# A change to a kernel

A Trainium2 kernel in raw Bass. Each change is traced through the code before it is run; then its result is given, and at the end why.

## The inputs

From the reference program:

~~~python
D_MODEL = 1024
BATCH = 1
SEQ = 1024
DEPTH = 1
D_MIX = D_MODEL
SSM_WIDTH = D_MIX // 2
SSM_GROUP = 16
SSM_GROUPS = SSM_WIDTH // SSM_GROUP
SSM_STATE = 64
MLA_HEADS = 4
QK_NOPE = 128
QK_ROPE = 64
QK_DIM = QK_NOPE + QK_ROPE
V_HEAD = 128
MLA_WIDTH = MLA_HEADS * V_HEAD
Q_LORA = 256
KV_LORA = 128
PLE_DIM = 256
ROPE_THETA = 10000.0
Q_BLOCK = 128
LN_EPS = 1e-5
RMS_EPS = 1e-6
DT_MIN = 1e-3
DT_MAX = 1e-1
MAX_POS_OFFSET = 4096
DEEPNORM_ALPHA = (2 * DEPTH) ** 0.25
DEEPNORM_BETA = (8 * DEPTH) ** -0.25
IN_SPLITS = (SSM_WIDTH, SSM_WIDTH, Q_LORA, KV_LORA, QK_ROPE, MLA_WIDTH)
D_IN = sum(IN_SPLITS)
IN_SPLIT_POINTS = tuple(int(v) for v in np.cumsum(IN_SPLITS)[:-1])
GRID_W = 64
HEAD_DIM = 64
N_HEADS_DIL = 8
N_HEADS_NA = 8
WIDTH_DIL = N_HEADS_DIL * HEAD_DIM
WIDTH_NA = N_HEADS_NA * HEAD_DIM
DIL_PATTERNS = ((128, 1), (512, 4), (2048, 16))
QUERY_BLOCK = 64
NA_ROWS_MAX = 8
NA_COLS = 16
T5_BUCKETS = 32
T5_MAX_DISTANCE = 1024
D_FF = 2816
CONV_WIDTH = 3
def setup_inputs(seed=0):
    out = dict(first_inputs(seed))
    for name, value in second_inputs(seed + 1).items():
        if name != "x":
            out[name + "_2"] = value
    return out
def setup_inputs(seed=0):
    import zlib
    import numpy as np
    out = dict(_drawn_inputs(seed))
    spreads = {}
    factors = {'a_re': 64.0,
     'a_im': 64.0,
     'log_dt': 64.0,
     'b_re': 64.0,
     'b_im': 64.0,
     'c_re': 64.0,
     'c_im': 64.0,
     'b_glu': 8.0,
     'q_norm_g': 8.0,
     'kv_norm_g': 8.0,
     'g_mix_2': 8.0,
     'g_ffn_2': 3.758,
     'conv_b_2': 8.0,
     'g_final_2': 2.704}
    for name, (base, spread) in spreads.items():
        noise = np.random.default_rng([zlib.crc32(name.encode()), seed]).standard_normal(out[name].shape)
        drawn = base * np.exp(spread * noise) if base else spread * noise
        out[name] = __import__('jax').numpy.asarray(drawn.astype(out[name].dtype))
    for name, factor in factors.items():
        out[name] = (out[name] * factor).astype(out[name].dtype)
    return out
~~~

## The kernel

This version passes the check below. Parts that the changes do not touch are left out, as marked.

~~~python
import math
from contextlib import ExitStack
import numpy as np
import concourse.bass as bass
from concourse import mybir
F32 = mybir.dt.float32
I32 = mybir.dt.int32
F32R = mybir.dt.float32r
ALU = mybir.AluOpType
ACT = mybir.ActivationFunctionType
P = 128
SEQ = 1024
# ... lines 13 to 15 left out
PAGE = 1024
# ... lines 17 to 21 left out
GROUPS, GC, STATE = 32, 16, 64
PAIRS = GROUPS // 2
# ... lines 24 to 28 left out
N_UP = 22
# ... lines 30 to 43 left out
def program(nc, t, out):
    with ExitStack() as ctx:
        sems = {}
        def S(name):
            if name not in sems:
                sems[name] = ctx.enter_context(nc.semaphore(name))
            return sems[name]
# ... lines 51 to 53 left out
        def cols(a, b, parts=P):
            if b <= FRONT * PAGE:
                return front[0:parts, a:b]
            return back[0:parts, a - FRONT * PAGE:b - FRONT * PAGE]
# ... lines 58 to 60 left out
        ps = ctx.enter_context(nc.psum_tensor("ps", [P, 8, BANK], F32))
        def sb(name, cols, dt=F32):
            return ctx.enter_context(nc.sbuf_tensor(f"sb_{name}", [P, cols], dt))
        def page(a, n=1, off=0):
            return cols(a * PAGE + off, (a + n) * PAGE + off)
# ... lines 66 to 73 left out
        eps = sb("eps", 2)
# ... lines 75 to 80 left out
        ones_q = sb("ones_q", P)
        ones_kv = sb("ones_kv", P)
        ada_raw = sb("ada_raw", 48)
        pick = sb("pick", P)
# ... lines 85 to 91 left out
        XN = pages(4, FT)
        XS = pages(12, 4)
        SS = page(12, 4).rearrange("p (i q n) -> p i q n", i=2, q=PAIRS)
# ... lines 95 to 102 left out
        UU = page(28, 4).rearrange("p (g n) -> p g n", g=GROUPS)
# ... lines 104 to 106 left out
        TM = page(36, 4).rearrange("p (g n) -> p g n", g=GROUPS)
        CP = cols(40 * PAGE, 40 * PAGE + 2 * PAIRS * 144).rearrange("p (i q n) -> p i q n", i=2, q=PAIRS)
# ... lines 109 to 116 left out
        COS, SIN = page(48), page(49)
# ... lines 118 to 213 left out
        DVE_STEP = {n: i + 1 for i, n in enumerate((
# ... lines 215 to 278 left out
        def attention_dve(dve, A, bufs, items, per_turn, turns, scale, before):
            SBUF, PTB = bufs
            n, step, used = len(items), 0, 0
            for what in steps_of(items, per_turn, turns):
# ... lines 283 to 295 left out
                if i < n:
                    bias, w = items[i][1:3]
# ... lines 298 to 324 left out
        def attention_act(act, A, bufs, items, scale):
            SBUF, PTB = bufs
            n = len(items)
            for i in range(n + LAG):
                if i < n:
# ... lines 330 to 333 left out
                    act.activation(SBUF[i % NSB][:, 0:w], SBUF[i % NSB][:, 0:w], ACT.Exp,
                                   bias=stat[:, 4 + i % 4:5 + i % 4], scale=scale,
# ... lines 336 to 611 left out
        def tiles_to(N, k):
            names = list(NORMS)
            return sum(NORMS[x] for x in names[:names.index(N)]) + k
        def norms_to(N):
            return list(NORMS).index(N) + 1
# ... lines 617 to 621 left out
        def sum_tiles(pe, bank, ones_, x, start, stop):
            for j in range(4):
                mm = pe.matmul(ps[32 * j:32 * j + 32, bank, 0:256], ones_[:, 0:32], x[:, 256 * j:256 * j + 256],
                               start=start, stop=stop)
            return mm
        def spread_tiles(pe, x, bank=4):
# ... lines 628 to 631 left out
        def norm_pe(pe, N, kts, src, ones_, centered, T, ready=None, parts=FT):
# ... lines 633 to 640 left out
                pe.wait_ge(S("norm_square"), tiles_to(N, k + 1))
                sum_tiles(pe, 2, ones_, T[k % 2], k == 0, k == kts - 1).then_inc(S("norm_square_used"), 1)
            pe.wait_ge(S("norm_rstd"), norms_to(N))
            spread_tiles(pe, T[2][:, 256:512]).then_inc(S("norm_spread"), 1)
# ... lines 645 to 668 left out
                sum_tiles(pe, 0, ones[:], T[k % 2], False, k == FT - 1).then_inc(S("norm_square_used"), 1)
            pe.wait_ge(S("norm_rstd"), norms_to(N))
            spread_tiles(pe, T[2][:, 256:512]).then_inc(S("norm_spread"), 1)
# ... lines 672 to 680 left out
        def final_sum_pe(pe, h):
            pe.wait_ge(S("tile_added"), added_to("final", 3))
            pe.wait_ge(S("x4_ready"), 5 if h == 0 else 8)
            for m in range(-1, 4):
                if m >= 0:
                    pe.wait_ge(S("norm_square"), final_squares(h, m))
# ... lines 687 to 690 left out
            mm.then_inc(S("norm_square_used"), 1)
        def final_spread_pe(pe, h):
            pe.wait_ge(S("norm_rstd"), norms_to("final") + h)
# ... lines 694 to 697 left out
            mm.then_inc(S("norm_spread"), 1)
        def final_square_act(act, h, m):
            act.wait_ge(S("x4_ready"), 4 + 4 * h + m + 1)
            if h:
                act.wait_ge(S("norm_square_used"), final_summed(0))
            act.activation(FINAL_SQUARES[m], half_of(X4[:, 4 + m, :], h), ACT.Square).then_inc(S("norm_square"), 1)
        def final_root_act(act, h):
            act.wait_ge(S("norm_square_used"), final_summed(h))
            at = slice(64 * h, 64 * h + 64)
            act.activation(FINAL_STD[at, 0:256], ps[at, FINAL_SUM[h], 0:256], ACT.Sqrt, bias=eps[at, 1:2])\
                .then_inc(S("norm_std"), 1)
# ... lines 709 to 713 left out
        def final_rstd_dve(dve, h):
            dve.wait_ge(S("norm_std"), norms_to("final") + h)
            at = slice(64 * h, 64 * h + 64)
            dve.reciprocal(FINAL_STD[at, 0:256], FINAL_STD[at, 0:256]).then_inc(S("norm_rstd"), 1)
        def final_scale_dve(dve, h, k):
            dve.wait_ge(S("norm_spread"), norms_to("final") + h)
            x = half_of(X4[:, k, :], h).rearrange("p (j t) -> p j t", j=2)
            dve.scalar_tensor_tensor(x, x, V("g_final", k), FINAL_SPREAD[h], ALU.mult, ALU.mult)\
                .then_inc(S("norm_ready"), 1)
        def root_act(act, N, T, epscol):
            act.wait_ge(S("norm_square_used"), summed_to(N, FT - 1))
            act.activation(T[2][:, 256:512], ps[:, 0, 0:256], ACT.Sqrt, bias=eps[:, epscol:epscol + 1])\
                .then_inc(S("norm_std"), 1)
        def squares_act(act, N, kts, src, epscol, centered, T):
            for k in range(kts):
                if centered:
                    act.wait_ge(S("norm_centred"), centred_to(N, k + 1))
                if k >= 2:
                    act.wait_ge(S("norm_square_used"), tiles_to(N, k - 1))
                act.activation(T[k % 2], src(k), ACT.Square).then_inc(S("norm_square"), 1)
            act.wait_ge(S("norm_square_used"), tiles_to(N, kts))
            act.activation(T[2][:, 256:512], ps[:, 2, 0:256], ACT.Sqrt, bias=eps[:, epscol:epscol + 1])\
                .then_inc(S("norm_std"), 1)
        def norm_act(act, N, kts, src, dst, gain, bias, epscol, centered, T):
            squares_act(act, N, kts, src, epscol, centered, T)
            for k in range(kts):
                act.wait_ge(S("norm_scaled"), tiles_to(N, k + 1))
                if bias is None:
                    act.activation(dst(k), dst(k), ACT.Copy, scale=gain(k)).then_inc(S("norm_ready"), 1)
                else:
                    act.activation(dst(k), dst(k), ACT.Identity, scale=gain(k), bias=bias(k))\
                        .then_inc(S("norm_ready"), 1)
        def norm_dve(dve, N, kts, src, dst, centered, T):
            rstd_dve(dve, N, kts, src, centered, T)
            for k in range(kts):
                dve.tensor_tensor(quarters(dst(k)), quarters(src(k)), SPREAD, ALU.mult).then_inc(S("norm_scaled"), 1)
        def rstd_dve(dve, N, kts, src, centered, T, between=None):
# ... lines 751 to 759 left out
            dve.wait_ge(S("norm_std"), norms_to(N))
            dve.reciprocal(T[2][:, 256:512], T[2][:, 256:512]).then_inc(S("norm_rstd"), 1)
            dve.wait_ge(S("norm_spread"), norms_to(N))
# ... lines 763 to 768 left out
                   ("m", 6), ("l", 5), ("m", 7), ("l", 6), ("l", 7)]
        MIX_ACT = ["root", ("y", 0), "dist", "copy", ("y", 1), ("h", 0), ("y", 2), ("h", 1), ("y", 3), ("h", 2), ("y", 4),
                   ("h", 3), ("y", 5), ("h", 4), ("y", 6), ("h", 5), ("y", 7), ("h", 6), ("h", 7)]
        def scaled_to(what):
            return tiles_to("ln_1", 0) + [x for x in MIX_DVE if x[0] in "zm" and x[1:] != "ean"].index(what) + 1
        def y_ready(k, what="y"):
# ... lines 775 to 813 stand in the diff
                dve.tensor_tensor(x, x, LATENT, ALU.mult).then_inc(S("norm_scaled"), 1)
        TEMPS_1 = (page(24), page(25), page(26))
        PP_BANK = (4, 5, 6, 7, 0, 1, 4, 5, 0, 1, 2, 0, 1, 2, 3, 2)
        def pp_half(pe, s):
            m, nt = divmod(s, 2)
            for kt in range(2):
# ... lines 820 to 823 left out
        def embed_pe(pe):
# ... lines 825 to 830 left out
            sum_tiles(pe, 3, ones[:], X_SUM, True, False)
            pe.wait_ge(S("landed3"), 16)
            sum_tiles(pe, 3, ones[:], XN[:, 6, :], False, False)
            sum_tiles(pe, 3, ones[:], XN[:, 7, :], False, True).then_inc(S("norm_mean"), 1)
# ... lines 835 to 840 left out
            for k in range(FT):
                if k == 2:
                    pp_half(pe, 10)
                pe.wait_ge(S("norm_square"), k + 1)
                sum_tiles(pe, 3, ones[:], TEMPS_1[k % 2], k == 0, k == FT - 1).then_inc(S("norm_square_used"), 1)
            pe.wait_ge(S("pp_free"), 4)
            pp_half(pe, 11)
            pe.wait_ge(S("norm_rstd"), 1)
            spread_tiles(pe, TEMPS_1[2][:, 256:512]).then_inc(S("norm_spread"), 1)
# ... lines 850 to 852 left out
            pe.wait_ge(S("norm_std"), 1)
# ... lines 854 to 856 left out
        def embed_act(act):
# ... lines 858 to 868 left out
            for k in range(FT):
                act.wait_ge(S("norm_centred"), k + 1)
                if k >= 2:
                    act.wait_ge(S("norm_square_used"), k - 1)
                act.activation(TEMPS_1[k % 2], XN[:, k, :], ACT.Square).then_inc(S("norm_square"), 1)
            projected(8, 2, 4)
            act.wait_ge(S("norm_square_used"), FT)
            act.activation(TEMPS_1[2][:, 256:512], ps[:, 3, 0:256], ACT.Sqrt, bias=eps[:, 0:1]).then_inc(S("norm_std"), 1)
# ... lines 877 to 879 left out
            for k in range(FT):
                act.wait_ge(S("norm_scaled"), k + 1)
                act.activation(XN[:, k, :], XN[:, k, :], ACT.Identity, scale=V("ln_emb_g", k), bias=V("ln_emb_b", k))\
                    .then_inc(S("norm_ready"), 1)
# ... lines 884 to 887 left out
        def embed_dve(dve, link):
# ... lines 889 to 901 left out
                    .then_inc(S("norm_centred"), 1)
            dve.wait_ge(S("norm_std"), 1)
            dve.reciprocal(TEMPS_1[2][:, 256:512], TEMPS_1[2][:, 256:512]).then_inc(S("norm_rstd"), 1)
            dve.wait_ge(S("norm_spread"), 1)
            for k in range(FT):
# ... lines 907 to 913 stand in the diff
        B_WOUT = 37
        B_WPG = B_WOUT + 16
        B_V1 = B_WPG + 16
        B_QK1 = B_V1 + 4
        B_V2 = B_QK1 + 16
# ... lines 919 to 927 left out
        class Blocks:
            def __init__(self, base, first, order, tile0, sum0, dve, dve0, act, act0):
                self.base, self.first, self.order = base, first, order
                self.at = {x: i for i, x in enumerate(self.order)}
                self.tiles, self.sums, self.paired = tile0 + 2 * first, sum0, base == B_WOUT2
                self.dve = {x: dve0 + i + 1 for i, x in enumerate(dve)}
                self.act = {x: act0 + i + 1 for i, x in enumerate(act)}
# ... lines 935 to 1010 left out
        def _(sp):
# ... lines 1012 to 1143 left out
            for h in range(2):
                for k in range(FT):
                    sp.wait_ge(S("norm_ready"), tiles_to("final", 8 * h + k + 1))
# ... lines 1147 to 1155 left out
        def _(pool):
            def ada_sum(a):
# ... lines 1158 to 1163 left out
                for s, w in enumerate((512, 256)):
# ... lines 1165 to 1168 left out
            pool.memset(TM, 0.0).then_inc(S("pool_step"), 1)
            pool.wait_ge(S("act_step"), ACT_STEP["c_ready"])
            for a in range(8):
                ada_sum(a)
            pool.wait_ge(S("dve_step"), DVE_STEP["tables_built"])
            pool.wait_ge(S("x_in_dram"), 16)
            for a in range(8, 15):
                for s in range(2 * (a - 8), min(2 * (a - 7), STEP)):
                    pool.dma_start(UU[s * GC:(s + 1) * GC, :, :],
                                   x_dram.rearrange("(g c) t -> c g t", c=GC)[:, :, s * CHUNKS:(s + 1) * CHUNKS])\
                        .then_inc(S("u_landed"), 16)
                if a == 12:
                    pool.wait_ge(S("pool_step"), POOL_STEP["tm_zero"])
                    pool.wait_ge(S("dve_step"), DVE_STEP["g_skip"])
                    for s in range(STEP):
                        pool.dma_start(TM[s * GC:(s + 1) * GC, :, s * GC:P], GSB[0:GC, :, 0:P - s * GC])\
                            .then_inc(S("tm_landed"), 16)
                ada_sum(a)
# ... lines 1187 to 1197 stand in the diff
                pool.dma_start(y_dram.rearrange("(g c) t -> c g t", c=GC)[:, :, s * CHUNKS:(s + 1) * CHUNKS],
                               UU[s * GC:(s + 1) * GC, :, :]).then_inc(S("y_in_dram"), 16)
            pool.wait_ge(S("y_in_dram"), 16 * STEP)
            pool.dma_start(YF, y_dram.rearrange("(k p) t -> p k t", p=P)).then_inc(S("yf_landed"), 16)
            pool.memset(zero[:], 0.0).then_inc(S("pool_step"), 1)
            pool.wait_ge(S("pool_step"), POOL_STEP["zero"])
            pool.wait_ge(S("glu_used"), 4)
            for k in range(4):
                pool.tensor_tensor(MH[k], GS[:, k, :], zero[:, 0:1].to_broadcast((P, PAGE)), ALU.add)\
# ... lines 1207 to 1210 left out
            def split(b, i=0, per=0):
                n, more = nth(b), KINDS[b - B_WOUT:b - B_WOUT + per].count("split")
                pool.wait_ge(S(f"w_landed{b % RING}"), i * (16 * per // RING) + 16 * (b // RING + 1))
                if (n >= 2 or per) and b < B_DOWN:
                    if 0 <= b - B_MERGE - 2 * N_GATES < 2:
                        pool.wait_ge(S("tile_done"), GATES.all_done() - 4 + 2 * (b - B_MERGE - 2 * N_GATES))
                    elif B_UP <= b < B_UP + 2:
                        pool.wait_ge(S("tile_done"), OUT.all_done() - 1 + b - B_UP)
                    elif b == B_UP + 2:
                        pool.wait_ge(S("up_low_used"), 1)
                    elif b == B_UP + 3:
                        pass
                    elif not B_WPG + 6 <= b < B_V1:
                        pool.wait_ge(S("w_used"), i * more + (B_WOUT + whole(b) - (2 if b == B_WPG + 4 else 1)))
                elif B_DOWN <= b < B_DOWN + 2:
                    pool.wait_ge(S("tile_done"), UP.all_done() - 4 + 2 * (b - B_DOWN))
                elif b == B_DOWN + N_UP - 1:
                    pool.wait_ge(S("ffn_split"), N_UP + 8)
                elif b >= B_DOWN + 2:
# ... lines 1230 to 1233 left out
                elif B_UP <= b < B_UP + 4:
                    high, low = w_parts_up(b - B_UP)
                elif b < B_DOWN + N_UP - 1:
# ... lines 1237 to 1239 left out
                if not (B_WPG + 6 <= b < B_V1 or b == B_UP + 3):
                    pool.tensor_tensor(high, raw, zero[:, 0:1].to_broadcast((P, PAGE)), ALU.add)\
# ... lines 1242 to 1337 left out
        def _(act):
# ... lines 1339 to 1341 left out
            act.activation(csilu[:], VV("c"), ACT.Silu).then_inc(S("act_step"), 1)
            act.activation(sm(3), sm(2), ACT.Exp).then_inc(S("act_step"), 1)
            act.wait_ge(S("dve_step"), DVE_STEP["dt_are"])
            act.activation(sm(6), sm(4), ACT.Exp).then_inc(S("act_step"), 1)
            act.wait_ge(S("dve_step"), DVE_STEP["theta_reduced"])
            act.activation(sm(7), sm(5), ACT.Sin).then_inc(S("act_step"), 1)
            act.activation(sm(8), sm(5), ACT.Sin, scale=0.5).then_inc(S("act_step"), 1)
            act.wait_ge(S("eps_set"), 2)
            act.activation(stat[:, 0:1], eps[:, 0:1], ACT.Sqrt)
# ... lines 1351 to 1353 left out
            act.dma_start(dsk[0:GC, :], t["dsk"]).then_inc(S("consts_landed"), 16)
            act.dma_start(rope_c[:], t["rope_c"]).then_inc(S("consts_landed"), 16)
            embed_act(act)
            def z(tile, dst, func):
                act.wait_ge(S("z_tile"), tile + 1)
# ... lines 1359 to 1362 left out
                act.activation(dst, src, func).then_inc(S("z_free"), 1)
            def ada_read(a0, n):
                act.wait_ge(S("raw_used" if a0 else "w_used"), ada_given(a0 + n - 1))
                act.activation(ada_raw[:, a0:a0 + n], ps[:, 4, 0:n], ACT.Copy, scale=float(D)).then_inc(S("ada_read"), 1)
# ... lines 1367 to 1369 left out
            act.wait_ge(S("z_free"), 4)
# ... lines 1371 to 1374 left out
            for x in range(8):
                act.wait_ge(S("ssm_ps"), x + 1)
                act.activation(PW[:, 2 * x:2 * x + 2, :, :].rearrange("p q i n -> p (q i n)"),
                               ps[:, 5 + x % 2, :], ACT.Copy).then_inc(S("ssm_ps_read"), 1)
            for x in range(8, 16):
                r, odd = (x - 8) // 2, x % 2
                act.wait_ge(S("ssm_ps"), x + 1)
                act.activation(GSB[0:GC, 8 * r + odd:8 * r + 8:2, :],
                               ps[0:GC, 5 + x % 2, :].rearrange("p (g n) -> p g n", g=4), ACT.Copy)\
# ... lines 1384 to 1419 stand in the diff
            ada_read(0, 16)
            for kt in range(8):
                act.wait_ge(S("kv_tile"), 4 + kt + 1)
                act.activation(VT[:, kt, :], ps[:, kt % 4, :], ACT.Copy).then_inc(S("kv_free"), 1)
            act.wait_ge(S("y_in_dram"), 16 * STEP)
# ... lines 1425 to 1430 left out
            for m in range(4):
# ... lines 1432 to 1434 left out
                act.activation(page(20 + m % 2), two(2 * (m % 2)), ACT.Sigmoid, bias=V("b_glu", m))\
                    .then_inc(S("glu_sig"), 1)
            act.activation(na_sum[:, 0:1], eps[:, 0:1], ACT.Exp)
# ... lines 1438 to 1446 left out
            def pg_high(m):
                b = B_WPG + 2 * m
                act.wait_ge(S(f"w_landed{b % RING}"), 16 * (b // RING + 1))
                act.wait_ge(S("w_used"), B_WOUT + whole(b) - (2 if m < 5 else 1))
# ... lines 1451 to 1458 left out
            act.activation(stat[:, 0:1], eps[:, 0:1], ACT.Sqrt)
            squares_act(act, "ln_1", FT, lambda k: X2[:, k, :], 0, True, TEMPS_3)
            act.wait_ge(S("norm_scaled"), scaled_to(("z", 0)))
# ... lines 1462 to 1465 left out
            def biased(k):
                act.wait_ge(S("norm_scaled"), scaled_to(("z", k)))
                act.activation(HV[:, k, :], X2[:, k, :], ACT.Identity, bias=V("ln_b", k)).then_inc(S("norm_ready"), 1)
            def root_mix():
                act.wait_ge(S("mean_square"), 1)
                act.activation(TEMPS_3[2][:, 512:768], TEMPS_3[2][:, 512:768], ACT.Sqrt, bias=eps[:, 1:2])\
                    .then_inc(S("norm_std"), 1)
# ... lines 1473 to 1481 left out
            def mixed_high(k):
                act.wait_ge(S("norm_scaled"), scaled_to(("m", k)))
                act.activation(HH[k], X2[:, k, :], ACT.Identity, scale=gains[:, k:k + 1], bias=ada[:, k:k + 1])\
                    .then_inc(S("norm_ready"), 1)
# ... lines 1486 to 1490 left out
            for what in MIX_ACT:
# ... lines 1492 to 1495 left out
                elif what == "copy":
                    act.wait_ge(S("norm_spread"), norms_to("rms_mix"))
# ... lines 1498 to 1501 left out
            def qk_tiles(A, a0):
                for m in range(8):
                    act.wait_ge(S(f"{A}_qk_tile"), m + 1)
                    src = two(2 * (m % 2))
                    if m < 4 and A == "na":
                        act.activation(QN2[:, m, :].rearrange("p (m r c) -> p m r c", m=8, c=8), by_tile(src),
                                       ACT.Copy, scale=HD ** -0.5).then_inc(S("na_qk_free"), 1)
                    elif m < 4:
                        act.activation(DQ[:, m, :].rearrange("p (b r j) -> p b r j", b=8, r=4),
                                       src.rearrange("p (b j r) -> p b r j", b=8, r=4),
                                       ACT.Copy, scale=HD ** -0.5).then_inc(S("dil_qk_free"), 1)
# ... lines 1513 to 1646 left out
                act.wait_ge(S("norm_scaled"), tiles_to("rms_ffn", k + 1))
                act.activation(HH[k], HV2[:, k, :], ACT.Identity, scale=gains[:, 8 + k:9 + k], bias=ada[:, 24 + k:25 + k])\
                    .then_inc(S("h_high"), 1)
            for k in range(FT):
                act.activation(HV2[:, k, :], HV2[:, k, :], ACT.Identity, scale=gains[:, 8 + k:9 + k],
                               bias=ada[:, 24 + k:25 + k]).then_inc(S("norm_ready"), 1)
# ... lines 1653 to 1664 left out
            def centre(n, half, src):
                if n > 0:
                    act.wait_ge(S("ffn_ready"), n)
                act.activation(UPB[:, half, :], src, ACT.Identity, scale=one(conv, n + (2 + half) * N_UP),
                               bias=one(conv, n + (6 + half) * N_UP)).then_inc(S("block_act"), 1)
# ... lines 1670 to 1759 left out
        def _(dve):
# ... lines 1761 to 1792 left out
            dve.tensor_tensor(sm(4), sm(3), sm(0), ALU.mult).then_inc(S("dve_step"), 1)
            tt(sm(5), sm(3), sm(1), ALU.mult)
            reduce_angle(sm(5), sm(9))
            dve.sem_inc(S("dve_step"), 1)
            embed_dve(dve, link)
            dve.wait_ge(S("act_step"), ACT_STEP["sin_ready"])
            dve.wait_ge(S("act_step"), ACT_STEP["mag_ready"])
# ... lines 1800 to 1852 left out
            dve.sem_inc(S("dve_step"), 1)
            kre, kim = (sm(x).unsqueeze(2).to_broadcast((P, PAIRS, GC)) for x in (11, 12))
# ... lines 1855 to 1857 left out
            Q0, Q1 = by_step(CP[:, 0], 9), by_step(CP[:, 1], 9)
            tc = cols(28 * PAGE, 28 * PAGE + PAIRS * 144).rearrange("p (q s c) -> p q s c", q=PAIRS, c=GC)
# ... lines 1860 to 1866 left out
            dve.sem_inc(S("dve_step"), 1)
# ... lines 1868 to 1881 left out
            dve.sem_inc(S("dve_step"), 1)
            dve.wait_ge(S("ssm_ps_read"), 16)
            dve.wait_ge(S("consts_landed"), 64)
            dve.wait_ge(S("consts_landed"), 64)
            dg = cols(_bc, _bc + GROUPS * GC, GC).rearrange("p (g c) -> p g c", g=GROUPS)
            tt(dg, ident[0:GC, 0:GC].unsqueeze(1).to_broadcast((GC, GROUPS, GC)),
               dsk[0:GC, :].unsqueeze(2).to_broadcast((GC, GROUPS, GC)), ALU.mult)
            tt(GSB[0:GC, :, 0:GC], GSB[0:GC, :, 0:GC], dg, ALU.add)
            dve.sem_inc(S("dve_step"), 1)
# ... lines 1891 to 1896 stand in the diff
            tt(S0, S0, E0, ALU.mult)
            tt(S0, S0, T2, ALU.add)
            tt(T2, S1, E0, ALU.mult)
            tt(T2, T2, T1, ALU.subtract)
            for q in range(PAIRS):
                decay = sm(6)[:, q:q + 1].to_broadcast((P, CHUNKS))
                dve.tensor_tensor_scan(T1[:, q, :], decay, S0[:, q, :], 0.0, ALU.mult, ALU.add)\
                    .then_inc(S("scanned"), 1)
# ... lines 1905 to 1910 stand in the diff
            tt(S0[:, :, 1:], S1[:, :, n1], E1[:, :, n1], ALU.mult)
            tt(S0[:, :, 1:], T2[:, :, n1], S0[:, :, 1:], ALU.subtract)
            tt(T2[:, :, n1], S1[:, :, n1], E0[:, :, n1], ALU.mult)
            tt(S1[:, :, 1:], T2[:, :, n1], T1[:, :, n1], ALU.add)
# ... lines 1915 to 1920 stand in the diff
            dve.wait_ge(S("consts_landed"), 64)
            link(dve.tensor_scalar(COS, COS, rope_c[:, 0:1], None, ALU.mult))
            reduce_angle(COS, SIN)
            dve.sem_inc(S("dve_step"), 1)
            dve.wait_ge(S("act_step"), ACT_STEP["rope_sin"])
# ... lines 1926 to 1934 stand in the diff
            dve.wait_ge(S("kr_landed"), 64)
            dve.wait_ge(S("ssm_ps"), 32)
            tt(KROT, page(46), COS, ALU.mult)
            tt(page(46), page(47), SIN, ALU.mult)
            tt(KROT, KROT, page(46), ALU.add)
            for m in range(2):
                dve.wait_ge(S("qr_tile"), m + 1)
                for i in range(2):
                    h = slice(64 * i, 64 * i + 64)
                    tt(QR[h, 2 * m + i, :], two(4 * m)[h, :], COS[h, :], ALU.mult)
                tt(page(46), two(4 * m + 2), SIN, ALU.mult)
                dve.sem_inc(S("qr_free"), 1)
                for i in range(2):
                    h = slice(64 * i, 64 * i + 64)
                    tt(QR[h, 2 * m + i, :], QR[h, 2 * m + i, :], page(46)[h, :], ALU.add)
            dve.sem_inc(S("dve_step"), 1)
# ... lines 1951 to 1961 left out
            def last_gated(i):
                if i == 1:
                    gated(3)
                elif i == 2:
# ... lines 1966 to 2010 left out
            dve.wait_ge(S("norm_std"), norms_to("ln_1"))
            dve.reciprocal(rstd, rstd).then_inc(S("norm_rstd"), 1)
            dve.wait_ge(S("norm_rstd"), norms_to("ln_1"))
            tt(square, ps[:, 3, 0:256], rstd, ALU.mult)
            link(dve.tensor_copy(B_MEAN, ps[:, 3, 256:257]))
            def mean_square():
                dve.wait_ge(S("norm_square_used"), tiles_to("rms_mix", FT))
# ... lines 2018 to 2021 left out
            def rstd_mix():
                dve.wait_ge(S("norm_std"), norms_to("rms_mix"))
                dve.reciprocal(square, square).then_inc(S("norm_rstd"), 1)
# ... lines 2025 to 2035 left out
                dve.tensor_tensor(X2[:, k, :], HV[:, k, :], RSTD_MIX, ALU.mult).then_inc(S("norm_scaled"), 1)
# ... lines 2037 to 2222 left out
            low(H_FFN, lambda k: HV2[:, k, :], lambda k: dve.wait_ge(S("norm_ready"), tiles_to("rms_ffn", k + 1)))
# ... lines 2224 to 2315 left out
        def _(pe):
            def block_landed(b, q=None):
                pe.wait_ge(S(f"w_landed{b % RING}"), 16 * (b // RING + 1) if q is None else q * 16 + 16)
            def tile(bank, slot, rhs, kts=FT, at=0, start=True, stop=True, k0=0, step=P, give_back=False, ready=None,
                     between=None):
                for k in range(kts):
# ... lines 2322 to 2325 left out
                    for nt in range(2):
# ... lines 2327 to 2329 left out
                        if give_back and k == 0 and nt == 0:
                            mm.then_inc(S("w_used"), 1)
# ... lines 2332 to 2345 left out
            def products(bank, w_high, w_low, high, low, give_back=None, ready=None, between=None, step=None, columns={}):
                for k in range(FT):
# ... lines 2348 to 2353 left out
                    for n, (w_, x_) in enumerate(((w_high, high), (w_high, low), (w_low, high))):
# ... lines 2355 to 2366 left out
            def with_ada(tiles, base, a0, done, free, rhs, ready=None):
                for m in range(*tiles):
                    b = base + 2 * m
                    block_landed(b)
                    if m >= 2:
                        pe.wait_ge(S(free), m - 1)
                    tile(2 * (m % 2), b % RING, rhs, ready=ready if m == 0 else None, give_back=m > 0,
                         between=(lambda: ada_column(a0 + m - 1, "w_used")) if m else None).then_inc(S(done), 1)
            pe.wait_ge(S("ones_set"), 1)
            embed_pe(pe)
            pe.wait_ge(S("act_step"), ACT_STEP["c_ready"])
            pe.wait_ge(S("pp_free"), 7)
            xn = lambda k: XN[:, k, :]
            with_ada((0, 8), 0, 0, "z_tile", "z_free", xn,
                     lambda k: pe.wait_ge(S("norm_ready"), tiles_to("ln_emb", k + 1)))
            pe.wait_ge(S("dve_step"), DVE_STEP["w_table"])
            pe.wait_ge(S("consts_landed"), 64)
            for x in range(8):
                if x >= 2:
                    pe.wait_ge(S("ssm_ps_read"), x - 1)
# ... lines 2387 to 2389 left out
                mm.then_inc(S("ssm_ps"), 1)
            pe.wait_ge(S("dve_step"), DVE_STEP["cp_table"])
            for x in range(8, 16):
                pe.wait_ge(S("ssm_ps_read"), x - 1)
                r, odd = (x - 8) // 2, x % 2
                h = slice(64 * odd, 64 * odd + 64)
                for j in range(4):
                    q = 4 * r + j
                    for i in range(2):
                        mm = pe.matmul(ps[0:GC, 5 + x % 2, j * P:(j + 1) * P], KB[h, i, q, :],
# ... lines 2400 to 2405 stand in the diff
                q4, i = (x - 16) // 2, x % 2
                for j in range(4):
                    q = 4 * q4 + j
                    for g2 in range(2):
                        mm = pe.matmul(ps[64 * g2:64 * g2 + 64, 5 + x % 2, j * P:(j + 1) * P],
# ... lines 2411 to 2445 stand in the diff
                if m == 0:
                    ada_column(15, "w_used")
            for kt in range(8):
                if kt == 0:
                    pe.wait_ge(S("kv_free"), 4)
                if kt >= 4:
# ... lines 2452 to 2455 left out
            pe.sem_inc(S("w_used"), 1)
            pe.wait_ge(S("norm_ready"), tiles_to("q_norm", 2))
# ... lines 2458 to 2465 left out
            pe.sem_inc(S("w_used"), 1)
            block_landed(B_UQ + 1)
            pe.wait_ge(S("q_free"), 4)
            for m in range(2):
                if m == 1:
                    pe.wait_ge(S("ada_read"), 1)
                    pe.wait_ge(S("ssm_ps_read"), 32)
# ... lines 2473 to 2476 left out
            pe.sem_inc(S("w_used"), 1)
            pe.wait_ge(S("yg_ready"), 4)
            pe.wait_ge(S("qr_free"), 1)
            for m in range(4):
# ... lines 2481 to 2486 left out
                if m % 2:
                    pe.wait_ge(S("glu_tile"), m + 1)
                    pe.sem_inc(S("w_used"), 1)
            pe.wait_ge(S("dve_step"), DVE_STEP["rotary_ready"])
# ... lines 2491 to 2518 left out
            for k in range(FT):
                pe.wait_ge(S("u_split"), k + 1)
                for m in range(2):
                    for nt in range(2):
                        mm = pe.matmul(ps[:, 2 * m + nt, :], w_parts_1(B_WPG + 2 * m)[0][:, k * P:(k + 1) * P],
                                       UL[k][:, nt * BANK:(nt + 1) * BANK], start=False, stop=k == FT - 1)
                        if k == FT - 1 and m and nt == 0:
                            mm.then_inc(S("w_used"), 1)
# ... lines 2527 to 2542 left out
                pe.wait_ge(S("norm_square"), tiles_to("ln_1", k + 1))
                sum_tiles(pe, 2, ones[:], TEMPS_3[k % 2], k == 0, k == FT - 1)
                sum_tiles(pe, 3, SUM_G2[:, k, :], TEMPS_3[k % 2], k == 0, k == FT - 1).then_inc(S("norm_square_used"), 1)
# ... lines 2546 to 2548 left out
                    spread_tiles(pe, TEMPS_3[2][:, 256:512]).then_inc(S("norm_spread"), 1)
                sum_tiles(pe, 1, SUM_GB[:, k, :], X2[:, k, :], k == 0, k == FT - 1).then_inc(S("norm_square_used"), 1)
# ... lines 2551 to 2558 left out
            spread_tiles(pe, TEMPS_3[2][:, 512:768], 0).then_inc(S("norm_spread"), 1)
# ... lines 2560 to 2583 left out
                    tile3(2 * (m % 2), n % 2, "w_used" if m else None,
                          between=(lambda: ada_column(a0 + m - 1, "raw_used")) if m else None)\
# ... lines 2586 to 2626 left out
                pe.sem_inc(S("w_used"), 1)
# ... lines 2628 to 2646 left out
            def block_products(X, inputs, free):
                for s, (n, p) in enumerate(X.order):
# ... lines 2649 to 2665 left out
                    for k in range(4):
                        high, low = block_input(X, p, k)
                        for q, (at, x) in enumerate(((0, high), (0, low), (BANK, high))):
                            mm = pe.matmul(o, parts[:, at + k * P:at + (k + 1) * P], x,
                                           start=p in (1, 2, 5) and k == 0 and q == 0, stop=k == 3 and q == 2,
                                           skip_group_check=True)
# ... lines 2672 to 2678 left out
                    mm = tile3(2 * i, n % 2, "w_used")
# ... lines 2680 to 2683 left out
            pe.sem_inc(S("w_used"), 1)
# ... lines 2685 to 2706 left out
            pe.sem_inc(S("w_used"), 1)
# ... lines 2708 to 2717 left out
            for s, (n, p) in enumerate(OUT.order):
# ... lines 2719 to 2727 left out
                for k in range(4):
# ... lines 2729 to 2733 left out
                    for q, (at, x) in enumerate(((0, high), (0, low), (BANK, high))):
                        mm = pe.matmul(o, parts[:, at + k * P:at + (k + 1) * P], x,
                                       start=p in (1, 2, 5) and k == 0 and q == 0, stop=k == 3 and q == 2,
                                       skip_group_check=True)
# ... lines 2738 to 2760 left out
                pe.wait_ge(S("norm_scaled"), tiles_to("rms_ffn", FT))
# ... lines 2762 to 2765 left out
                products(4 + 2 * half, *w_parts_up(2 + half), HH, HL, "w_used").then_inc(S("tile_done"), 1)
# ... lines 2767 to 2807 left out
def kernel(**inputs):
# ... lines 2809 to 2817 left out
    def cols(v):
        return v.reshape(-1, P).T
# ... lines 2820 to 2897 left out
~~~

## The check

Each version is built for the chip and then run in the instruction-level simulator with its race detector on. The run must end, and the outputs must be finite and agree with the reference within bounds. A version can fail by a data race, a semaphore race, a deadlock, NaN or inf, wrong values, a read of memory that it has not written, or a refusal by the build. The simulator fills memory that was never written with NaN and refuses most reads of bytes that still belong to an earlier tile.

## Change 1, to the kernel above

~~~diff
--- before.py
+++ after.py
@@ -775,39 +775,45 @@
             return tiles_to("ln_1", 0) + [x for x in MIX_ACT if x[0] in "yh"].index((what, k)) + 1
         def squares_to(N, k):
             return tiles_to(N, k) - (FT if N in SUMMED else 0)
-        LATENT = ps[:, 0:4, 0:256]
+        LATENT = ps[:, 5:7, :].rearrange("p b (h t) -> p (b h) t", h=2)
         def latent(i):
             return (CKV, "kv_norm", V("kv_norm_g", 0)) if i == 0 else (CQ[:, i - 1, :], "q_norm", V("q_norm_g", i - 1))
         def latent_sums_pe(pe, i):
             pe.wait_ge(S("norm_square"), tiles_to("kv_norm", i + 1))
-            ones_ = ones_q if i else ones_kv
-            sum_tiles(pe, 7, ones_[:], TEMPS_2[i % 2], i < 2, i != 1).then_inc(S("norm_square_used"), 1)
+            ones_, at = ones_q if i else ones_kv, 256 if i else 0
+            for j in range(4):
+                mm = pe.matmul(ps[32 * j:32 * j + 32, 7, at:at + 256], ones_[:, 0:32],
+                               TEMPS_2[0][:, 256 * j:256 * j + 256], start=i < 2, stop=i != 1)
+            mm.then_inc(S("norm_square_used"), 1)
         def latent_spread_pe(pe, N):
             pe.wait_ge(S("norm_rstd"), norms_to(N))
             if N == "q_norm":
                 pe.wait_ge(S("norm_scaled"), tiles_to("kv_norm", 1))
             else:
-                pe.wait_ge(S("z_free"), 16)
-            for j in range(4):
+                pe.wait_ge(S("ssm_ps_read"), 24)
+            for j in (0, 2, 1, 3):
                 at = slice(32 * j, 32 * j + 32)
-                mm = pe.matmul(ps[:, j, 0:256], pick[at, :], TEMPS_2[2][at, 256:512], start=True, stop=True)
+                if j == 1:
+                    mm.then_inc(S("half_spread"), 1)
+                    pe.wait_ge(S("half_spread"), 2 if N == "q_norm" else 1)
+                mm = pe.matmul(LATENT[:, j, :], pick[at, :], LATENT_ROOT[N][at, :], start=True, stop=True)
             mm.then_inc(S("norm_spread"), 1)
         def latent_square_act(act, i):
-            if i == 2:
-                act.wait_ge(S("norm_square_used"), tiles_to("kv_norm", 1))
-            act.activation(TEMPS_2[i % 2], latent(i)[0], ACT.Square).then_inc(S("norm_square"), 1)
+            if i:
+                act.wait_ge(S("norm_square_used"), tiles_to("kv_norm", i))
+            act.activation(TEMPS_2[0], latent(i)[0], ACT.Square).then_inc(S("norm_square"), 1)
         def latent_root_act(act, N, i):
             act.wait_ge(S("norm_square_used"), tiles_to("kv_norm", i + 1))
-            if N == "q_norm":
-                act.wait_ge(S("norm_spread"), norms_to("kv_norm"))
-            act.activation(TEMPS_2[2][:, 256:512], ps[:, 7, 0:256], ACT.Sqrt, bias=eps[:, 1:2]).then_inc(S("norm_std"), 1)
+            at = 256 if N == "q_norm" else 0
+            act.activation(LATENT_ROOT[N], ps[:, 7, at:at + 256], ACT.Sqrt, bias=eps[:, 1:2]).then_inc(S("norm_std"), 1)
         def latent_gain_act(act, i):
             x, _, gain = latent(i)
             act.wait_ge(S("norm_scaled"), tiles_to("kv_norm", i + 1))
             act.activation(x, x, ACT.Copy, scale=gain).then_inc(S("norm_ready"), 1)
+        def latent_rstd_dve(dve, N):
+            dve.wait_ge(S("norm_std"), norms_to(N))
+            dve.reciprocal(LATENT_ROOT[N], LATENT_ROOT[N]).then_inc(S("norm_rstd"), 1)
         def latent_dve(dve, N, tiles):
-            dve.wait_ge(S("norm_std"), norms_to(N))
-            dve.reciprocal(TEMPS_2[2][:, 256:512], TEMPS_2[2][:, 256:512]).then_inc(S("norm_rstd"), 1)
             dve.wait_ge(S("norm_spread"), norms_to(N))
             for i in tiles:
                 x = quarters(latent(i)[0])
@@ -907,7 +913,10 @@
                 dve.wait_ge(S("norm_centred"), k + 1)
                 dve.tensor_tensor(quarters(XN[:, k, :]), quarters(XN[:, k, :]), SPREAD, ALU.mult)\
                     .then_inc(S("norm_scaled"), 1)
-        TEMPS_2 = (page(45), page(46), cols(44 * PAGE + 512, 45 * PAGE))
+        TEMPS_2 = (cols(48 * PAGE + 512, 49 * PAGE + 512),)
+        LATENT_ROOT = {N: cols(49 * PAGE + 512 + 256 * i, 49 * PAGE + 768 + 256 * i)
+                       for i, N in enumerate(("kv_norm", "q_norm"))}
+        STATE_BANK = (5, 6, 2, 3)
         TEMPS_3 = (page(12), page(13), page(14))
         BLOCKS_WIN = 32
         B_UKV, B_UQ, B_GLU = 32, 33, 35
@@ -1187,11 +1196,10 @@
             pool.wait_ge(S("dve_step"), DVE_STEP["states_ready"])
             pool.dma_start(page(47).bitcast(I32), t["pos"].partition_broadcast(P)).then_inc(S("pos_landed"), 16)
             ada_sum(15)
-            pool.wait_ge(S("norm_ready"), tiles_to("q_norm", 2))
+            pool.wait_ge(S("dve_step"), DVE_STEP["cm_zero"])
             for half in range(2):
                 pool.dma_start(page(46)[64 * half:64 * half + 64, :], KR[0:64, :]).then_inc(S("kr_landed"), 16)
                 pool.dma_start(page(47)[64 * half:64 * half + 64, :], KR[64:128, :]).then_inc(S("kr_landed"), 16)
-            pool.wait_ge(S("dve_step"), DVE_STEP["cm_zero"])
             pool.dma_start(CM[:, SEQ - P:SEQ], t["causal"]).then_inc(S("cm_landed"), 16)
             pool.wait_ge(S("ssm_ps_read"), 32)
             for s in range(STEP):
@@ -1384,36 +1392,39 @@
                     .then_inc(S("ssm_ps_read"), 1)
             for tile in range(8, 12):
                 z(tile, CQ[:, tile - 8, :] if tile < 10 else (CKV if tile == 10 else KR), ACT.Copy)
+                if tile == 10:
+                    act.wait_ge(S("dve_step"), DVE_STEP["g_skip"])
+                    act.wait_ge(S("z_free"), 11)
+                    latent_square_act(act, 0)
             act.wait_ge(S("u_landed"), 16 * STEP)
             for x in range(16, 24):
                 q4, i = (x - 16) // 2, x % 2
                 act.wait_ge(S("ssm_ps"), x + 1)
                 act.activation(SS[:, i, 4 * q4:4 * q4 + 4, :].rearrange("p q n -> p (q n)"),
                                ps[:, 5 + x % 2, :], ACT.Copy).then_inc(S("ssm_ps_read"), 1)
+                if x == 16:
+                    latent_square_act(act, 1)
+                if x == 20:
+                    latent_square_act(act, 2)
+            latent_root_act(act, "kv_norm", 2)
+            latent_root_act(act, "q_norm", 2)
             act.wait_ge(S("tm_landed"), 16 * STEP)
             for tile in range(12, 16):
                 z(tile, GM[:, tile - 12, :], ACT.Silu)
-            act.wait_ge(S("dve_step"), DVE_STEP["states_ready"])
-            latent_square_act(act, 0)
-            latent_square_act(act, 1)
-            act.wait_ge(S("dve_step"), DVE_STEP["angle_reduced"])
-            act.activation(SIN, COS, ACT.Sin).then_inc(S("act_step"), 1)
-            act.activation(page(47), COS, ACT.Sin, scale=0.5).then_inc(S("act_step"), 1)
+                if tile == 14:
+                    latent_gain_act(act, 0)
+            latent_gain_act(act, 1)
+            latent_gain_act(act, 2)
             for x in range(24, 32):
                 r, odd = (x - 24) // 2, x % 2
                 act.wait_ge(S("ssm_ps"), x + 1)
                 act.activation(UU[:, 8 * r + odd:8 * r + 8:2, :],
-                               ps[:, 5 + x % 2, :].rearrange("p (g n) -> p g n", g=4), ACT.Copy)\
+                               ps[:, STATE_BANK[(x - 24) % 4], :].rearrange("p (g n) -> p g n", g=4), ACT.Copy)\
                     .then_inc(S("ssm_ps_read"), 1)
-                if x == 25:
-                    latent_root_act(act, "kv_norm", 0)
-                    latent_square_act(act, 2)
-                if x == 26:
-                    latent_gain_act(act, 0)
-                    latent_root_act(act, "q_norm", 2)
-                if x == 28:
-                    latent_gain_act(act, 1)
-                    latent_gain_act(act, 2)
+                if x == 27:
+                    act.wait_ge(S("dve_step"), DVE_STEP["angle_reduced"])
+                    act.activation(SIN, COS, ACT.Sin).then_inc(S("act_step"), 1)
+                    act.activation(page(47), COS, ACT.Sin, scale=0.5).then_inc(S("act_step"), 1)
             for m in range(4):
                 act.wait_ge(S("kv_tile"), m + 1)
                 act.activation(KN[:, m, :], two(2 * (m % 2)), ACT.Copy).then_inc(S("kv_free"), 1)
@@ -1891,6 +1902,7 @@
             T1 = page(32, 2).rearrange("p (q n) -> p q n", q=PAIRS)
             T2 = page(34, 2).rearrange("p (q n) -> p q n", q=PAIRS)
             dve.wait_ge(S("ssm_ps_read"), 24)
+            latent_rstd_dve(dve, "kv_norm")
             E0, E1, S0, S1 = EE[:, 0], EE[:, 1], SS[:, 0], SS[:, 1]
             tt(T1, S0, E1, ALU.mult)
             tt(T2, S1, E1, ALU.mult)
@@ -1905,6 +1917,8 @@
                 dve.tensor_tensor_scan(S1[:, q, :], decay, T2[:, q, :], 0.0, ALU.mult, ALU.add)\
                     .then_inc(S("scanned"), 1)
             dve.wait_ge(S("scanned"), 2 * PAIRS)
+            latent_rstd_dve(dve, "q_norm")
+            latent_dve(dve, "kv_norm", (0,))
             n1 = slice(0, CHUNKS - 1)
             tt(T2[:, :, n1], T1[:, :, n1], E0[:, :, n1], ALU.mult)
             tt(T1[:, :, n1], T1[:, :, n1], E1[:, :, n1], ALU.mult)
@@ -1915,6 +1929,7 @@
             link(dve.memset(S0[:, :, 0:1], 0.0))
             link(dve.memset(S1[:, :, 0:1], 0.0))
             dve.sem_inc(S("dve_step"), 1)
+            latent_dve(dve, "q_norm", (1, 2))
             pos_i = page(47).bitcast(I32)
             dve.wait_ge(S("pos_landed"), 16)
             link(dve.tensor_copy(COS, pos_i))
@@ -1926,9 +1941,6 @@
             link(dve.tensor_scalar(SIN, SIN, rope_c[:, 1:2], None, ALU.mult))
             tt(COS, page(47), page(47), ALU.mult)
             link(dve.tensor_scalar(COS, COS, -2.0, 1.0, ALU.mult, ALU.add))
-            latent_dve(dve, "kv_norm", (0,))
-            latent_dve(dve, "q_norm", (1, 2))
-            dve.wait_ge(S("norm_ready"), tiles_to("q_norm", 2))
             link(dve.memset(CM, 0.0))
             dve.sem_inc(S("dve_step"), 1)
             link(dve.memset(QR, 0.0))
@@ -2400,6 +2412,7 @@
                                        CP[h, i, q, 0:P], start=i == 0, stop=i == 1)
                 mm.then_inc(S("ssm_ps"), 1)
             with_ada((8, 12), 0, 0, "z_tile", "z_free", xn)
+            latent_sums_pe(pe, 0)
             pe.wait_ge(S("u_landed"), 16 * STEP)
             for x in range(16, 24):
                 pe.wait_ge(S("ssm_ps_read"), x - 1)
@@ -2411,35 +2424,45 @@
                                        PW[:, q, i, 64 * g2:64 * g2 + 64], UU[:, 2 * q + g2, :],
                                        start=True, stop=True)
                 mm.then_inc(S("ssm_ps"), 1)
-            with_ada((12, 16), 0, 0, "z_tile", "z_free", xn)
+                if x == 19:
+                    latent_sums_pe(pe, 1)
+            latent_sums_pe(pe, 2)
+            with_ada((12, 14), 0, 0, "z_tile", "z_free", xn)
+            latent_spread_pe(pe, "kv_norm")
+            with_ada((14, 15), 0, 0, "z_tile", "z_free", xn)
+            latent_spread_pe(pe, "q_norm")
+            with_ada((15, 16), 0, 0, "z_tile", "z_free", xn)
             pe.wait_ge(S("dve_step"), DVE_STEP["states_ready"])
             pe.wait_ge(S("tm_landed"), 16 * STEP)
-            for x in range(24, 32):
-                pe.wait_ge(S("ssm_ps_read"), x - 1)
-                r, odd = (x - 24) // 2, x % 2
-                h = slice(64 * odd, 64 * odd + 64)
+            pe.wait_ge(S("norm_scaled"), tiles_to("q_norm", 2))
+            for r in range(4):
+                if r == 1:
+                    pe.wait_ge(S("z_free"), 16)
+                elif r >= 2:
+                    pe.wait_ge(S("ssm_ps_read"), 22 + 2 * r)
+                def state(j, odd):
+                    return ps[:, STATE_BANK[2 * (r % 2) + odd], j * P:(j + 1) * P]
                 for j in range(4):
-                    q = 4 * r + j
-                    o = ps[:, 5 + x % 2, j * P:(j + 1) * P]
-                    mm = pe.matmul(o, TM[:, 2 * q + odd, :], UU[:, 2 * q + odd, :], start=True, stop=False)
-                    if x == 24 and j == 0:
-                        mm.then_inc(S("w_used"), 1)
+                    for odd in range(2):
+                        g = 8 * r + 2 * j + odd
+                        mm = pe.matmul(state(j, odd), TM[:, g, :], UU[:, g, :], start=j == 0, stop=False,
+                                       skip_group_check=True)
+                        if r == 0 and j == 0 and odd == 0:
+                            mm.then_inc(S("w_used"), 1)
+                for j in range(4):
                     for i in range(2):
-                        mm = pe.matmul(o, CP[h, i, q, GC:GC + P], SS[h, i, q, :], start=False, stop=i == 1)
-                mm.then_inc(S("ssm_ps"), 1)
-                if x == 25:
-                    latent_sums_pe(pe, 0)
-                if x == 26:
-                    latent_spread_pe(pe, "kv_norm")
-                    latent_sums_pe(pe, 1)
-                    latent_sums_pe(pe, 2)
-                if x == 28:
-                    latent_spread_pe(pe, "q_norm")
-            pe.wait_ge(S("norm_scaled"), tiles_to("q_norm", 2))
+                        for odd in range(2):
+                            h, q = slice(64 * odd, 64 * odd + 64), 4 * r + j
+                            mm = pe.matmul(state(j, odd), CP[h, i, q, GC:GC + P], SS[h, i, q, :], start=False,
+                                           stop=j == 3 and i == 1, skip_group_check=True)
+                            if j == 3 and i == 1:
+                                mm.then_inc(S("ssm_ps"), 1)
             pe.wait_ge(S("norm_ready"), tiles_to("kv_norm", 1))
             b = B_UKV
             block_landed(B_UKV)
             for m in range(4):
+                if m == 1:
+                    pe.wait_ge(S("ssm_ps_read"), 32)
                 if m >= 2:
                     pe.wait_ge(S("kv_free"), m - 1)
                 tile(2 * (m % 2), b % RING, lambda k: CKV, kts=1, at=m * P).then_inc(S("kv_tile"), 1)
~~~

### Trace

1. The hunks, in order.
- `LATENT` moves from banks 0–3 to banks 5, 6, as four 256-column quarters.
- `latent_sums_pe`: bank 7, kv at columns 0:256, q at 256:512, source always `TEMPS_2[0]`.
- `latent_spread_pe`: waits `ssm_ps_read` 24 instead of `z_free` 16; order 0, 2, 1, 3; new `half_spread`.
- Square and root: one square buffer, new `LATENT_ROOT[N]`; the reciprocal becomes `latent_rstd_dve`.
- `TEMPS_2` and `LATENT_ROOT` lie in pages 48 and 49; `STATE_BANK = (5, 6, 2, 3)`.
- pool: `cm_zero` now gates the `KR` DMAs.
- act: squares, roots and gains move earlier; state reads use `STATE_BANK`; Sin moves to x = 27.
- dve: rstd and scaling move into the scan section; the `norm_ready` wait before `memset(CM)` goes.
- pe: sums and spreads move earlier; the state loop pairs banks; `ssm_ps_read` 32 at m = 1.

2. Counters. Tile order is ln_emb 8, kv_norm 1, q_norm 2, so the three latent tiles count 9, 10, 11. `norm_std`, `norm_rstd` and `norm_spread` reach 2 for kv and 3 for q. Each is raised by one engine here, in kv-then-q order, so the values keep their meaning.

3. `TEMPS_2[0]` reuse. Square 0 follows `act.wait_ge(S("z_free"), 11)`, so `CKV` and both `CQ` tiles are complete. Square i waits `norm_square_used` 8 + i, raised by the last matmul of sum i − 1. Can this cycle? Square 1 at x = 16 needs sum 0, which pe issues before x = 16. Sum 1 after x = 19 needs square 1, already issued. Square 2 at act x = 20 needs sum 1, which precedes pe x = 20. Sum 2 follows x = 23. No cycle appears. `g_skip` needs `ssm_ps_read` 16, raised before act's z tiles 8–11.

4. Bank 7 written-bits. Sum 0 starts at 0:256. Sum 1 has `start=True` at 256:512 in the same quadrants. The Trainium skill, page PSUM — Partial Sum Buffer, states that a first matmul clears bits and not data over bank × quadrant. The kv group is finished, so its data stays. Sum 2 adds where sum 1 set the bits. Both roots wait `tiles_to("kv_norm", 3)` = 11, after the last write to bank 7, so act never meets pe there.

5. Spread and row tiles. Quarters j = 0, 1 are bank 5, j = 2, 3 bank 6, and j picks row group 32·j. The same page warns that two row tiles may not write one bank together. Order 0 (bank 5), 2 (bank 6), then `half_spread` on matmul 2, then 1 and 3. The Trainium skill, page TensorE: Matmul & The Clock Gate, states that matmuls complete in program order, so the wait covers matmul 0 as well. Values are 1 for kv and 2 for q, matching the call order. `start=True` on j = 1 clears only bits of quarter 0, which is complete.

6. Banks 5, 6 in time. The kv spread waits `ssm_ps_read` 24, the last act read of x = 23. dve reads `LATENT` after `norm_spread` 2. The q spread waits `norm_scaled` 9. State r = 0 waits `tiles_to("q_norm", 2)` = 11, after both q scalings. The last pe writes of x = 22, 23 were completed before those act reads. The q spread and r = 0 are separated through dve. Each handover has its wait.

7. Cycle test there. pe's q spread needs `norm_rstd` 3 and the kv scaling; dve issues both after `scanned`, needing only the q root and the kv spread. act's gain 0 after tile 14 needs `norm_scaled` 9; tile 14 precedes the q spread. Tile 15 follows it and waits `z_free` 14. dve's `states_ready` precedes `latent_dve(dve, "q_norm", (1, 2))`, which needs only the q spread. Gains 1, 2 precede act x = 24, and pe's r = 0 does not wait on them. The chain advances.

8. State loop. r = 0: banks 5, 6, `ssm_ps` 25, 26 in odd order 0, 1. r = 1: banks 2, 3 after `z_free` 16, tile 15 having used them. r = 2: waits 26, the reads x = 24, 25 of banks 5, 6. r = 3: waits 28, reads x = 26, 27. act's `STATE_BANK[(x - 24) % 4]` equals `2 * (r % 2) + odd`. `start=j == 0` clears each bank once; j = 1..3 overwrite cleared columns and the `CP` matmuls add. The row tiles odd 0 and odd 1 write different banks. All `TM` matmuls read `UU` before `ssm_ps` rises, and act writes only groups 8r..8r+7. Then kv tile m = 0 uses banks 0, 1, free since `z_free` 16, and m = 1 waits 32 for banks 2, 3.

9. Sin at x = 27 needs `angle_reduced`: `pos_landed`, `states_ready` and the q scaling, none behind x = 27. Order within `act_step` is unchanged.

10. Pages 48 and 49 are `COS` and `SIN`. Later use: `tensor_copy(COS, pos_i)` overwrites the first half of `TEMPS_2[0]`, last read by sum 2, which precedes `norm_std` 2 that dve waited on. `reduce_angle(COS, SIN)` writes over the roots, last read by the q spread, waited through `norm_spread` 3. Earlier use: the offset 512 leaves 48·PAGE..+512 alone, and `g_skip` orders square 0 after dve's table work. `EE`, `KB`, `PW` and `GSB` are defined in left-out lines, so an overlap cannot be shown. The new `act.wait_ge(S("tm_landed"))` position is after the squares, which matters only if `GSB` lies there.

11. dve neighbours. The reciprocals are read only by pe through `norm_rstd`. The scalings touch `CKV`, `CQ` and one PSUM input, disjoint from `T1`, `T2`, `SS`. Both are legal operands.

12. Removed waits. `memset(CM)` lost `norm_ready` 11. Its successor `rope_sin` covers it: act issues gains 0–2 before the Sin, and dve waits `ACT_STEP["rope_sin"]`. Those gains complete eight instructions earlier and carry their own increment, which dve no longer observes; this counts only if `CM` overlaps `CKV` or `CQ`, and pe still reads those later, so they are not overlapped. The old buffers, pages 44–46, are no longer latent temporaries. The `KR` DMAs into pages 46, 47 now wait `cm_zero`, after `tt(COS, page(47), page(47), ALU.mult)`, which is tighter than before. `w_used` still rises once at the first state matmul, after tile 15.

13. Weighing. No printed line shows an unordered pair, a miscount or a cycle. The riskiest new access is act's write of `TEMPS_2[0]` in pages 48–49, closed by `act.wait_ge(S("dve_step"), DVE_STEP["g_skip"])` as far as the printed layout goes; next is the shared bank 5, closed by `half_spread`. The forecast is a pass, with a data race as the likeliest alternative.

Verdict before the run: it passes the check (chance of passing: 66 in 100).

### Result

The version passed the check. It also gave the right result on a Trainium2 chip.

## Why change 1 passed

A near version failed with a data race:

~~~text
PsumBankConflict: PSUM bank conflict (core 0): Activation READ(ps) and the earlier PE WRITE(ps) both use PSUM bank 7, partitions 0-31, and nothing orders them: the earlier instruction is PE instruction #456 and engine Activation is only synchronized with PE instructions through #455.
Prior Instruction I-8687 :  PE Matmult wait:S[norm_square]>=11 out=[dt.float32@ps_set+3840:[[4096, 32], [1, 256]]] in=[dt.float32@back_set+37376:[[38912, 128], [1, 256]], dt.float32@sb_ones_q_set:[[128, 128], [1, 32]]] start_tensor_calc=False stop_tensor_calc=True tile_size=(128, 32) tile_position=(0, 0) 
[cut]
~~~

From that version to this one:

~~~diff
--- before.py
+++ after.py
@@ -792,6 +792,9 @@
             else:
                 pe.wait_ge(S("ssm_ps_read"), 24)
-            for j in range(4):
+            for j in (0, 2, 1, 3):
                 at = slice(32 * j, 32 * j + 32)
+                if j == 1:
+                    mm.then_inc(S("half_spread"), 1)
+                    pe.wait_ge(S("half_spread"), 2 if N == "q_norm" else 1)
                 mm = pe.matmul(LATENT[:, j, :], pick[at, :], LATENT_ROOT[N][at, :], start=True, stop=True)
             mm.then_inc(S("norm_spread"), 1)
@@ -802,5 +805,5 @@
         def latent_root_act(act, N, i):
             act.wait_ge(S("norm_square_used"), tiles_to("kv_norm", i + 1))
-            at = 256 if i else 0
+            at = 256 if N == "q_norm" else 0
             act.activation(LATENT_ROOT[N], ps[:, 7, at:at + 256], ACT.Sqrt, bias=eps[:, 1:2]).then_inc(S("norm_std"), 1)
         def latent_gain_act(act, i):
@@ -1404,5 +1407,5 @@
                 if x == 20:
                     latent_square_act(act, 2)
-            latent_root_act(act, "kv_norm", 0)
+            latent_root_act(act, "kv_norm", 2)
             latent_root_act(act, "q_norm", 2)
             act.wait_ge(S("tm_landed"), 16 * STEP)
~~~

The tightest place is PSUM bank 7, which now holds the kv sum in columns 0:256 and the q sum in 256:512. The Trainium skill, page PSUM — Partial Sum Buffer, states the rule: two engines in one bank × quadrant collide even on disjoint columns. The message applies the same rule.

The near version called `latent_root_act(act, "kv_norm", 0)`, which waits for `tiles_to("kv_norm", 1)` = 9, only the kv sum. The message names I-8687: it waits `norm_square>=11`, has start False and stop True, and writes at offset 3840 = 7·512 + 256. That is the first matmul of `latent_sums_pe(pe, 2)`, PE #456. Activation is synchronized through #455, which fits its wait `ssm_ps` 24 on the last matmul of x = 23, issued just before that sum. The printed message does not name the reader; it is likely the kv Sqrt of `ps[:, 7, 0:256]`.

This version calls `latent_root_act(act, "kv_norm", 2)`. It waits for `norm_square_used` 11, raised by the last matmul of sum 2, so both roots follow all three sums. `at = 256 if N == "q_norm" else 0` keeps the kv root on columns 0:256 now that i is 2 for both calls. The near version on a chip: not run.

The trace in hindsight. Step 4 decided the reported pair in bank 7: both roots wait for 11, after sum 2. Step 13 ranked `TEMPS_2[0]` and bank 5 above bank 7.

Step 12 is false once. "Eight instructions earlier" holds for gain 0 only; gains 1 and 2 are issued six and five instructions before the first Sin. "Tighter than before" is true only in that `cm_zero` also follows `memset(CM, 0.0)`: the old `norm_ready` 11 already followed `tt(COS, page(47), page(47), ALU.mult)`, because the scalings stood after it.

Step 2 assumed the left-out `NORMS`; `norm_square>=11` confirms the count. Step 10 rested on unprinted `EE`, `KB`, `PW`, `GSB` and `reduce_angle`, step 12 on unprinted `CM`. The pass shows no race there.

To carry over. When two sums are packed into one PSUM bank, check that each reader waits for the last matmul into that bank and quadrant, not only for the sum in its own columns, unless pe waits for that read before it writes the other sum. If the index of that wait also selected the columns, check that the columns still match.
